# A change to a kernel

A Trainium2 kernel in raw Bass. Each change is traced through the code before it is run; then its result is given, and at the end why.

## The inputs

From the reference program:

~~~python
D_MODEL = 1024
BATCH = 1
SEQ = 256
DEPTH = 2
DEC_BATCH = 8
DEC_SEQ = 4
PAST_LEN = 256
PAGE_SIZE = 128
HEAD_DIM = 64
H_A = 8
H_B = 8
MIX_W_EVEN = (H_A + H_B) * HEAD_DIM
DIL_PATTERNS = ((128, 1), (512, 4), (2048, 16))
WINDOW_MAX = 2048
DIL_Q_BLOCK = 64
SB_Q_BLOCK = 128
SB_BIAS_INIT = -6.0
H_C = 4
DK_C = 128
DV_C = 128
H_D = 16
P_D = 64
N_D = 64
G_D = 4
D_INNER_D = H_D * P_D
CONV_W = 4
CONV_DIM = D_INNER_D + 2 * G_D * N_D
MIX_W_ODD = H_C * DV_C + D_INNER_D
IN_W_ODD = 2 * H_C * DK_C + 2 * H_C * DV_C + D_INNER_D + CONV_DIM + H_D
CHUNK = 64
D_FF = 2816
N_EXPERTS = 8
TOP_K = 2
D_FF_E = 3584
N_EVEN = (DEPTH + 1) // 2
N_ODD = DEPTH // 2
EPS = 1e-6
kernel_name = 'hybrid_dilated_stickbreak_hgrn2_mamba2_step'
~~~

The reference program's inputs, by name, type and shape:

~~~text
x_prompt: float32 [1, 256, 1024]
x_sample: float32 [8, 4, 1024]
cache_win_k: float32 [8, 1, 256, 8, 64]
cache_win_v: float32 [8, 1, 256, 8, 64]
cache_sb_k: float32 [20, 1, 128, 8, 64]
cache_sb_v: float32 [20, 1, 128, 8, 64]
page_table: int32 [8, 2]
state_hgrn: float32 [8, 1, 4, 128, 128]
state_ssm: float32 [8, 1, 16, 64, 64]
state_conv: float32 [8, 1, 3, 1536]
norm_mix_even: float32 [1, 1024]
w_in_even: float32 [1, 1024, 3072]
w_out_even: float32 [1, 1024, 1024]
sb_bias: float32 [1, 8]
norm_ffn_even: float32 [1, 1024]
w1_ffn: float32 [1, 1024, 2816]
w3_ffn: float32 [1, 1024, 2816]
w2_ffn: float32 [1, 2816, 1024]
norm_mix_odd: float32 [1, 1024]
w_in_odd: float32 [1, 1024, 4624]
hgrn_lb_logits: float32 [2, 512]
hgrn_gain: float32 [1, 512]
conv_w: float32 [1, 4, 1536]
conv_b: float32 [1, 1536]
dt_bias: float32 [1, 16]
a_log: float32 [1, 16]
d_skip: float32 [1, 16]
ssm_gain: float32 [1, 1024]
w_out_odd: float32 [1, 1536, 1024]
norm_ffn_odd: float32 [1, 1024]
w_router: float32 [1, 1024, 8]
we1: float32 [1, 8, 1024, 3584]
we3: float32 [1, 8, 1024, 3584]
we2: float32 [1, 8, 3584, 1024]
norm_final: float32 [1024]
~~~

## The kernel

This version passes the check below. Parts that the changes do not touch are left out, as marked.

~~~python
from contextlib import ExitStack, nullcontext
import concourse.bass as bass
import numpy as np
from concourse import mybir
F32 = mybir.dt.float32
F32R = mybir.dt.float32r
I32 = mybir.dt.int32
ALU = mybir.AluOpType
ACT = mybir.ActivationFunctionType
AX = mybir.AxisListType.X
P = 128
D = 1024
DC = D // P
TP = 256
NB, NT = 8, 4
TS = NB * NT
T = TP + TS
TILES = ((0, P), (P, P), (TP, TS))
# ... lines 19 to 27 left out
NE = 8
FE = 3584
FEC = FE // P
EPS = 1e-6
# ... lines 32 to 35 left out
CAP = 96
GROUP = 32
# ... lines 38 to 46 left out
IN_ODD_BLOCKS = (6, 7, 8, 9, 1, 0, 3, 4, 5, 2)
# ... lines 48 to 96 left out
    core = {k: np.asarray(v, np.float32) for k, v in c.items()}
# ... lines 98 to 131 left out
    at, out = 0, {}
# ... lines 133 to 136 left out
class Count:
    def __init__(self, sem):
        self.sem, self.total, self.base = sem, 0, 0
    def up(self, by=1):
        self.total += by
        return self.sem, by
    def at(self, n):
        assert self.base + n > 0
        return self.sem, self.base + n
    def all(self):
        return self.sem, self.total
class Kernel:
    def __init__(self, nc, ctx, ins, outs, core, attn):
        self.nc, self.ins, self.outs = nc, ins, outs
# ... lines 151 to 154 left out
        self.ps = ctx.enter_context(nc.psum_tensor("ps", [P, 8, 512], F32))
        self.residual = self.sb(ctx, "residual", [P, DC, T])
        self.act = self.sb(ctx, "act", [P, DC, T])
        self.core = self.sb(ctx, "core", [P, self.core_n])
# ... lines 159 to 175 left out
    def count(self, name):
        if name not in self.counts:
            self.counts[name] = Count(self.ctx.enter_context(self.nc.semaphore(name)))
        return self.counts[name]
# ... lines 180 to 183 left out
    def warm(self, pe, bank, times):
        for _ in range(times):
            pe.matmul(self.ps[:, bank, 0:T], self.const("ident"), self.ones_wide[:, :], start=True, stop=True)
    def const(self, name):
        a, b = self.core_at[name]
        return self.core[:, a:b]
# ... lines 190 to 192 left out
    def weight_blocks(self):
        i = self.ins
        cols = lambda w, a, n: (w[0].rearrange("(k p) n -> p k n", p=P)[:, :, a:a + n], "cols", n)
        rows = lambda w, a, n: (w[0].rearrange("(k p) n -> p k n", p=P)[:, a:a + n, :], "rows", n)
# ... lines 197 to 211 left out
    def stream(self, sp, upto):
        for n in range(self.issued, min(upto, len(self.blocks))):
# ... lines 214 to 218 left out
            if how == "pair":
                for w, name in enumerate(("w1_ffn", "w3_ffn")):
                    part = self.ins[name][0].rearrange("(k p) n -> p k n", p=P)[:, :, 256 * src:256 * src + 256]
# ... lines 222 to 228 left out
class LateNorm:
    def __init__(self, k, gain, parts, rstd, lead=0):
        self.k, self.parts, self.rstd, self.first, self.lead = k, parts, rstd, VEC[gain], lead
        self.rounded, self.rest = k.count("x_rounded"), k.count("x_rest")
        self.squared, self.folded, self.summed = k.count("squared"), k.count("sq"), k.count("sum")
# ... lines 234 to 245 left out
    def square(self, act):
        for n in range(2):
            at = slice(4 * n, 4 * n + 4)
            act.activation(self.k.act[:, at, :], self.k.residual[:, at, :], ACT.Square).then_inc(*self.squared.up())
    def fold(self, dve):
        sq = self.k.act
        dve.wait_ge(*self.squared.at(2))
        for n in (4, 2, 1):
            dve.tensor_tensor(sq[:, 0:n, :], sq[:, 0:n, :], sq[:, n:2 * n, :], ALU.add).then_inc(*self.folded.up())
            if n > 1:
                dve.wait_ge(*self.folded.at(3 - n // 2))
    def sum(self, pe, bank):
        pe.wait_ge(*self.folded.at(3))
        pe.matmul(self.k.ps[:, bank, 0:T], self.k.const("ones"), self.k.act[:, 0, :], start=True, stop=True).then_inc(*self.summed.up())
    def take_mean(self, dve, bank):
        dve.wait_ge(*self.summed.at(1))
        dve.tensor_scalar(self.rstd[:, :], self.k.ps[:, bank, 0:T], 1.0 / D, EPS, ALU.mult, ALU.add).then_inc(*self.mean.up())
# ... lines 263 to 302 left out
        at = slice(2 * n, 2 * n + 2)
# ... lines 304 to 314 left out
        for n, bank in enumerate(banks):
# ... lines 316 to 324 left out
class Split:
# ... lines 326 to 336 left out
        for h, (n, _, _, _) in enumerate(self.halves):
# ... lines 338 to 352 left out
    def round_hi(self, act, h):
        if h >= len(self.halves):
            return
        n, first, raw, _ = self.halves[h]
# ... lines 357 to 360 left out
        act.copy(self.view(self.hi, h), raw).then_inc(*self.hi_done.up())
# ... lines 362 to 367 left out
    def products(self, pe, out, h, cols, rows, x, first, last, source=None, lo_at=None):
# ... lines 369 to 381 left out
class RouterHead:
    def __init__(self, k, work, early_up):
        self.k, self.early_up = k, early_up
        flat = k.act[:, :, :].rearrange("p c t -> p (c t)")
        self.rows = [flat[:, 0:D], flat[:, D:2 * D]]
        self.wr = flat[:, 2 * D:2 * D + 64].rearrange("p (c e) -> p c e", c=DC)
        self.lg = flat[:, 2 * D + 64:2 * D + 88].rearrange("p (i e) -> p i e", i=3)
# ... lines 389 to 395 stand in the diff
        self.part_scored, self.part_kept, self.kept, self.chose = (k.count(x) for x in ("scored_s", "copied_s", "keys_copied_dve", "weighed_s"))
        at = k.core_at["ssd_past"][0]
        self.last_gain = k.core[:, at:at + D]
        self.gain_of_quarter = k.core[:, at + D:at + D + 256]
        self.wr_in, self.weighted, self.scored, self.turned, self.added, self.step = (k.count(n) for n in (
            "late_in", "weighted", "scored", "turned", "residual_added", "dve_step"))
    def turned_at(self, i, u):
        return self.k.ps[0:TILES[i][1], 1 + 3 * u + i, :]
    def load(self, sp):
        k = self.k
        sp.dma_start(self.wr, k.ins["w_router"][0].rearrange("(c p) e -> p c e", p=P)).then_inc(*self.wr_in.up(16))
        sp.dma_start(self.gain, k.ins["norm_ffn_odd"][0].unsqueeze(0).broadcast_to([P, D])).then_inc(*self.gains_in.up(16))
        sp.dma_start(self.last_gain, k.ins["norm_final"].unsqueeze(0).broadcast_to([P, D])).then_inc(*self.gains_in.up(16))
        for q in range(4):
            src = k.ins["norm_ffn_odd"][0].rearrange("(c q r) -> q c r", q=4, r=GROUP)[q:q + 1]
            sp.dma_start(self.gain_of_quarter[GROUP * q:GROUP * q + GROUP, :].rearrange("p (c r) -> p c r", c=DC), src.broadcast_to([GROUP, DC, GROUP]))\
              .then_inc(*self.gains_in.up(16))
        for c in range(EARLY_UP):
            sp.dma_start(self.early_up[:, UP_COLS * c:UP_COLS * c + UP_COLS], up_block(k, slice(0, 1), 0, "we1", c)).then_inc(k.count(f"up_loaded{c}").sem, 16)
# ... lines 415 to 421 stand in the diff
        dve.tensor_tensor(self.wr, self.wr, gain, ALU.mult).then_inc(*self.weighted.up())
    def score(self, pe, c):
        k = self.k
        if c == 0:
            pe.wait_ge(*self.weighted.at(1))
        pe.wait_ge(*self.added.at(c + 1))
        mm = pe.matmul(k.ps[0:NE, 0, 0:T], self.wr[:, c, :], k.residual[:, c, :], start=c == 0, stop=c == DC - 2)
        if c == DC - 2:
            mm.then_inc(*self.part_scored.up())
# ... lines 431 to 444 stand in the diff
        for i, (a, n) in enumerate(TILES):
            mm = pe.transpose(self.turned_at(i, c // 4)[:, P * (c % 4):P * (c % 4) + P], k.residual[:, c, a:a + n], k.const("ident"))
        if c % 4 == 3:
# ... lines 448 to 484 stand in the diff
        dve.wait_ge(*self.step.all())
# ... lines 486 to 491 stand in the diff
        then(dve.tensor_tensor(eq[:, :, :, :], other, mine, ALU.is_equal))
        earlier = k.const("earlier_expert").rearrange("p (e f) -> p e f", e=NE).unsqueeze(1).broadcast_to([P, 3, NE, NE])
        then(dve.tensor_tensor(eq[:, :, :, :], eq[:, :, :, :], earlier, ALU.mult))
        then(dve.tensor_tensor(gt[:, :, :, :], gt[:, :, :, :], eq[:, :, :, :], ALU.add))
        then(dve.tensor_reduce(chosen[:, :, :], gt[:, :, :, :], AX, ALU.add))
        valid = k.const("valid").rearrange("p (i e) -> p i e", i=3)
        dve.scalar_tensor_tensor(chosen[:, :, :], chosen[:, :, :], 2.0, valid, ALU.is_lt, ALU.mult).then_inc(*self.chose.up())
def gemm_rows(k, tag, first, total, x, source=None, norm=None, head=None, weights=None, hidden=None, late=None, within=None):
    half_done, added = k.count("row_half_done"), k.count("residual_added")
# ... lines 501 to 503 left out
    with ExitStack() as s:
# ... lines 505 to 512 left out
        with k.stage(within) as block:
# ... lines 514 to 546 left out
            def _(act):
                for h in range(len(halves)):
# ... lines 549 to 552 left out
                    if norm and h == 0:
                        norm.roots(act, source.sum_banks)
                        for p in range(EARLY_PIECES, PIECES):
                            act.copy(piece(sp_.view(sp_.hi, 0), p), piece(halves[0][2], p)).then_inc(*sp_.hi_done.up())
                    elif h >= sp_.made:
                        sp_.round_hi(act, h)
                    if hidden and h == 1:
# ... lines 560 to 565 stand in the diff
                        act.wait_ge(*added.at(m + 1))
                        late.round_chunk(act, m, k.residual[:, m, :])
            @block.vector
            def _(dve):
# ... lines 570 to 588 left out
                if head:
                    head.weigh(dve)
                for m in range(DC):
# ... lines 592 to 597 stand in the diff
            late.lead = -in_time
def copy(eng, out, in_):
    return eng.copy(out, in_) if eng.engine == mybir.EngineType.Activation else eng.tensor_copy(out, in_)
def stage_load_qkv(k, qkv, keys, bias, bias8, pages):
    nc, ins = k.nc, k.ins
# ... lines 603 to 606 left out
    with ExitStack() as s:
        tok = k.sb(s, "tok", [P, 3, D])
        rows = k.sb(s, "rows", [P, P])
        parts = parts_of(k, s, "_qkv", DC)
        rstd = k.sb(s, "rstd_qkv", [P, T])
        const_in, vec_in, x_in, x_late, second_in = (k.count(n) for n in ("const_in", "vec_in", "x_in", "rows_in", "late_in"))
        turned, copied, vec_ready = k.count("turned"), k.count("copied"), k.count("first_ready")
# ... lines 614 to 617 left out
        with k.stage() as block:
            sp_.start()
            @block.sync
            def _(sp):
# ... lines 622 to 626 left out
                sp.dma_start(tok[:, 0:2, 512:D], prompt[:, :, 512:D]).then_inc(*x_late.up(16))
# ... lines 628 to 640 left out
            def _(pe):
                def turn(c):
                    if c >= 6:
                        pe.wait_ge(*copied.at(c - 5))
                        pe.wait_ge(*norm.rest.at(c - 5))
                    for i, (a, n) in enumerate(TILES):
                        mm = pe.transpose(k.ps[:, bank_of(c), a:a + n], tok[0:n, i, P * c:P * c + P], ident[0:n, 0:n])
                    mm.then_inc(*turned.up())
# ... lines 649 to 652 left out
                ident = k.const("ident")
# ... lines 654 to 711 left out
            def _(dve):
# ... lines 713 to 716 left out
                def keep(c):
                    dve.wait_ge(*norm.rounded.at(c + 1))
                    dve.tensor_copy(k.residual[:, c, :], k.ps[:, bank_of(c), 0:T]).then_inc(*copied.up())
# ... lines 720 to 747 left out
def stage_attention(k, qkv, v_tokens, k_tokens, keys, soft0, prob, x, own, bias, bias8, pages):
# ... lines 749 to 751 left out
    W_S = PAST + TS
    with ExitStack() as s:
# ... lines 754 to 769 left out
        scored, taken, z_ready, exped, shifted, weighed, turned, copied, mixed, out = (k.count(n) for n in (
            "scored", "scores_taken", "z_ready", "exped", "shifted", "weighed", "turned", "copied", "mixed", "mixed_out"))
        copied_late, scaled, summed = k.count("copied_odd"), k.count("scaled"), k.count("summed")
        placed, keys_turned, scored_s, z_ready_s, exped_s, shifted_s, weighed_s, turned_s, copied_s, mixed_s, masked_s, collected_s, out_s = (k.count(n) for n in (
# ... lines 774 to 786 left out
        with k.stage() as block:
# ... lines 788 to 827 left out
            def _(pe):
                ident = k.const("ident")
# ... lines 830 to 838 left out
                def scores(i):
# ... lines 840 to 850 left out
                def turn(i):
                    if i == 0:
                        pe.wait_ge(*weighed.at(1))
                        for eng in range(2):
                            pe.wait_ge(*kv_copied[eng].at(6))
                    if i >= 1:
                        pe.wait_ge(*copied.at(i))
                    if i >= 3:
                        pe.wait_ge(*copied_late.at(sum(steps[n][1] for n in range(i))))
                    if i >= 1:
                        pe.wait_ge(*weighed.at(i + 1))
                    for kt in range(steps[i][1] + 1):
                        for j in range(4):
                            mm = pe.transpose(k.ps[:, 2 + kt, P * j:P * j + P], prob[:, i % 2, j, P * kt:P * kt + P], ident)
                    mm.then_inc(*turned.up())
# ... lines 866 to 876 left out
                def mix(i):
# ... lines 878 to 888 left out
                    for kt, j in [(kt, j) for pair in ((0, 2), (1, 3)) for kt in range(t + 1) for j in pair]:
                        h, r = 2 * (4 * m + 2 * g + j % 2) + j // 2, HD * (j // 2)
                        mm = pe.matmul(k.ps[r:r + HD, 4, P * (j % 2):P * (j % 2) + P],
                                       v_tokens[:, kt, HD * h:HD * h + HD], probT[:, kt, j, :], start=kt == 0, stop=kt == t,
                                       skip_group_check=True)
# ... lines 894 to 1004 left out
                def then(ins, sig=dve_step):
                    ins.then_inc(*sig.up())
                    dve.wait_ge(*sig.all())
# ... lines 1008 to 1189 left out
                def then(ins, sig=act_step):
                    ins.then_inc(*sig.up())
                    act.wait_ge(*sig.all())
# ... lines 1193 to 1341 left out
    done, added = k.count("product_done"), k.count("residual_added")
# ... lines 1343 to 1388 left out
        self.rounded, self.rest, self.before = k.count("rounded"), k.count("rest"), 0
# ... lines 1390 to 1475 left out
    hidden.before = FC - 1
Q, F_, V, G, Z, X, DT = 0, 4, 8, 12, 16, 24, 36
# ... lines 1478 to 1483 left out
    dt_block, halves, x, rstd, SUM, HELD = IN_ODD_BLOCKS.index(9), in_odd_halves(k), norm.parts, norm.rstd, 6, -norm.lead
# ... lines 1485 to 1492 left out
    par_in, raw_ready, log_ready, a_ready, dt_done, sums, ended, diffed = (k.count("d_" + n) for n in (
        "par_in", "raw", "log", "a", "dt", "sums", "ended", "diff"))
    act_step, dve_step = k.count("act_step"), k.count("dve_step")
    acum, wend = dta["acum"], dta["wend"]
    f, keep = proj[:, F_:F_ + 4, :], hg["k"]
# ... lines 1498 to 1578 left out
                def then(ins):
                    ins.then_inc(*act_step.up())
                    act.wait_ge(*act_step.all())
# ... lines 1582 to 1638 left out
                def then(ins, sig=dve_step):
                    ins.then_inc(*sig.up())
                    dve.wait_ge(*sig.all())
# ... lines 1642 to 1735 left out
def stage_hgrn(k, proj, hg, mixed_out, dt, dta, par):
# ... lines 1737 to 1744 left out
    with ExitStack() as s:
# ... lines 1746 to 1761 left out
        sq, rs = k0, q0
# ... lines 1763 to 1793 left out
        SIDE, SUM = (6, 7, 4, 2, 6, 7, 6, 7), (3, 5, 4)
# ... lines 1795 to 1827 left out
                def then(ins, sig=dve_step):
                    ins.then_inc(*sig.up())
                    dve.wait_ge(*sig.all())
# ... lines 1831 to 1916 left out
                def square(n):
                    dst = (prompt_of(sq)[:, 0:512], prompt_of(sq)[:, 512:1024], sample_of(sq))[n]
                    act.wait_ge(*n_["y_dot"].at(n + 1))
                    act.activation(dst, k.ps[:, n, 0:dst.shape[1]], ACT.Square, scale=P ** -0.5).then_inc(*n_["sq"].up())
# ... lines 1921 to 2104 left out
                def sum_squares(n):
                    src = (prompt_of(sq)[:, 0:512], prompt_of(sq)[:, 512:1024], sample_of(sq))[n]
                    pe.wait_ge(*n_["sq"].at(n + 1))
                    if n:
                        pe.wait_ge(*n_["kd_copied"].at(1 + n))
                    pe.matmul(k.ps[:, SUM[n], 0:src.shape[1]], k.const("ones"), src, start=True, stop=True).then_inc(*n_["sum"].up())
# ... lines 2111 to 2144 left out
    rows = dta["rows_dram"].ap()[4 * n:4 * n + 4, :].unsqueeze(0).broadcast_to([P, 4, TP])
    sp.dma_start(dta["rows"][:, n % 2, :, :], rows).then_inc(*landed.up(16))
    dta["rows_in"].append(landed.all())
def stage_ssd(k, proj, xc, dta, mixed_out, source):
    dtt, at_s, rows, rows_s, ebc = (dta[x] for x in ("tok", "tok_s", "rows", "rows_s", "ebc"))
    first_out = 4
    dve_step = k.count("dve_step")
    with ExitStack() as s:
# ... lines 2153 to 2185 left out
        with k.stage() as block:
# ... lines 2187 to 2201 left out
            def _(pe):
# ... lines 2203 to 2250 left out
                def sum_squares(g):
                    pe.wait_ge(*n_["sq"].at(2 * g + 3))
                    if g == 0:
                        pe.wait_ge(*ys_done.at(1))
                    if g == 1:
                        pe.wait_ge(*n_["statep"].at(1))
                    if g >= 2:
                        pe.wait_ge(*n_["root"].at(2 * g - 3))
                    for u in range(2):
                        mm = pe.matmul(k.ps[:, SUM_BANKS[g], 0:T], k.const("ones"), dta["sq"][:, 2 * g + u, :], start=u == 0, stop=u == 1)
                    mm.then_inc(*n_["sum"].up())
# ... lines 2262 to 2285 left out
                for q in range(4):
                    for J in range(2):
                        r = half(q // 2)
                        mm = pe.matmul(k.ps[quarter(q), 3 + q // 2, TS * J:TS * J + TS], xc[r, 8 + J, TP:T], xc[r, 10 + J, TP:T], start=True, stop=True,
                                       skip_group_check=True)
# ... lines 2291 to 2342 left out
            def _(dve):
                def then(ins, sig=dve_step):
                    ins.then_inc(*sig.up())
                    dve.wait_ge(*sig.all())
                def score(j):
                    m = dec[j % 4]
                    dve.wait_ge(*n_["exp"].at(j + 1))
                    dve.tensor_tensor(m[:, :, :], m[:, :, :], gm[:, j // 2, :].unsqueeze(1).broadcast_to([P, 2, 384]), ALU.mult)\
                       .then_inc(*n_["scores"].up())
# ... lines 2352 to 2376 left out
                dve.tensor_tensor(by_skip[:, :, :], k.const("ident").unsqueeze(1).broadcast_to([P, 8, P]),
                                  dta["skip"][:, :].unsqueeze(2).broadcast_to([P, 8, P]), ALU.mult).then_inc(*skip_made.up())
# ... lines 2379 to 2403 left out
                for par in range(2):
                    r, step = half(par), 2 * TS + NT
# ... lines 2406 to 2456 left out
            def _(act):
# ... lines 2458 to 2474 left out
                def square(j):
                    act.wait_ge(*n_["y_taken"].at(j + 1))
                    act.activation(dta["sq"][:, j, 0:TP], mixed_out[:, first_out + j, 0:TP], ACT.Square).then_inc(*n_["sq"].up())
# ... lines 2478 to 2544 left out
    at = r % DOWN_SLOTS
# ... lines 2546 to 2552 left out
def stage_experts(k, moe, head, within):
# ... lines 2554 to 2556 left out
    I = ITEMS
    raw, table, pick = (moe[x] for x in ("raw", "table", "pick"))
    lg, chosen, sums = head.lg, head.chosen, head.sums
    with ExitStack() as s:
# ... lines 2561 to 2564 left out
        tail = k.sb(s, "tail_rows", [TS, D])
        stat = k.sb(s, "row_stat", [P, 3, 2])
        tok = k.sb(s, "xn_tokens", [P, 3, D])
        rows = [head.rows[0], head.rows[1], tail[:, :]]
        first = [tok[0:n, i, :] for i, (_, n) in enumerate(TILES)]
        slots = k.sb(s, "slots", [P, CAP])
        at_first = k.sb(s, "at_first", [P, 3, CAP])
        rstd = k.sb(s, "rstd_tokens", [P, 3])
# ... lines 2573 to 2575 left out
        rank = k.sb(s, "rank", [P, 3, NE])
        spot = k.sb(s, "spot", [P, 2, 3, NE])
        spot0 = k.sb(s, "first_spot", [P, 3])
# ... lines 2579 to 2601 left out
        down_loaded = [k.count(f"down_loaded{c}").sem for c in range(DOWN_SLOTS)]
        vals_in, rows_in, added, squared, ready, rooted, done, stored = (k.count(x) for x in (
            "vals_in", "rows_in", "residual_added", "squared", "mean", "root", "normed", "stored"))
# ... lines 2605 to 2610 stand in the diff
            return eng.value_load(table[0:1, ITEMS + 1:ITEMS + 2], min_val=NE - 1, max_val=MAX_ITEMS - 1)
        def homes_of(i):
            n = TILES[i][1]
            at = k.ps[:, 6, 256 * i:256 * i + 256] if i < 2 else k.ps[:, 7, 512 - 2 * TS:512]
# ... lines 2615 to 2620 stand in the diff
            def _(sp):
                def free_up(i, b):
                    sp.wait_ge(up_used, i * UP + (b - UP_SLOTS + 2))
# ... lines 2624 to 2637 left out
                def expert(i):
                    return bass.ds(sp.value_load(table[0:1, bass.ds(i, 1)], min_val=0, max_val=NE - 1), 1)
                late = range(DOWN_SLOTS, DOWN)
                e = slice(0, 1)
                sp.wait_ge(*head.all_read)
# ... lines 2643 to 2649 stand in the diff
                for r in range(FIRST_DOWNS, DOWN_SLOTS):
                    load_down(k, sp, moe, e, r)
                sp.wait_ge(*tabled.at(1))
# ... lines 2653 to 2674 left out
                for i, (a, n) in enumerate(TILES):
                    sp.wait_ge(*done.at(i + 1))
                    dst = k.outs[0][0, a:a + n, :] if i < 2 else k.outs[1].rearrange("b t d -> (b t) d")
                    sp.dma_start(dst, rows[i]).then_inc(*stored.up(16))
                sp.wait_ge(*stored.at(96))
            @block.gpsimd
            def _(pool):
# ... lines 2682 to 2688 left out
                with pool.Fori(0, last) as i:
                    turn, taken = pool.compute_val(i + 1), pool.compute_val(i + 2)
                    placed = [pool.compute_val(i * 48 + 16), pool.compute_val(i * 48 + 32)]
                    pool.wait_ge(*xn_in)
                    pool.wait_ge(pick_ready, turn)
                    gather(k, pool, moe, moe["pick_now"])
                    pool.wait_ge(*xn_in)
                    pool.wait_ge(y_copied, turn)
# ... lines 2697 to 2702 left out
                                                bass.IndirectOffsetOnAxis(moe["home_now"][:, g:g + 1], 0), y[:, g, :], None).then_inc(y_stored, 16)
            @block.tensor
            def _(pe):
# ... lines 2706 to 2714 stand in the diff
                            pe.wait_ge(up_loaded[c], 16)
                            block_of = head.early_up[:, UP_COLS * c:UP_COLS * c + UP_COLS].rearrange("p (q n) -> p q n", q=4)
                            for q in range(4):
                                mm = pe.matmul(k.ps[32 * q:32 * q + 32, g, 0:FW], xg[:, c, g, :], block_of[:, q, :],
# ... lines 2719 to 2727 stand in the diff
                        open_item()
                    else:
                        pe.wait_ge(xg_ready, i + 1)
# ... lines 2731 to 2759 left out
                def find():
                    pe.wait_ge(*slotted.at(4))
# ... lines 2762 to 2765 left out
                    mm.then_inc(*found.up())
# ... lines 2767 to 2771 left out
                def combine():
# ... lines 2773 to 2775 left out
                    for i, (a, n) in enumerate(TILES):
                        if i == 2:
                            pe.wait_ge(*added.at(7))
                        for g in range(3):
                            for q in range(4):
# ... lines 2781 to 2802 stand in the diff
                pe.wait_ge(*tabled.at(1))
                last = n_before_last(pe)
                with pe.Fori(NE - 2, last) as i:
# ... lines 2806 to 2809 left out
            def _(dve):
# ... lines 2811 to 2814 left out
                def then(ins, sig=dve_step):
                    ins.then_inc(*sig.up())
                    dve.wait_ge(*sig.all())
                dve.memset(cum[:, 0:1], 0.0).then_inc(*dve_step.up())
# ... lines 2819 to 2837 stand in the diff
                    then(dve.tensor_tensor(raw[:, g, :], k.ps[:, (0, 2, 3)[g], 0:256], head.gain_of_quarter, ALU.mult))
                    ins = dve.transpose(xg[:, :, g, :], raw[:, g, :].rearrange("p (j r) -> p j r", r=GROUP))
# ... lines 2840 to 2849 stand in the diff
                then(dve.tensor_tensor_scan(cum[:, 1:NE + 1], k.ones_wide[:, 0:NE], cnt[:, :], 0.0, ALU.mult, ALU.add))
                then(dve.scalar_tensor_tensor(rank[:, :, :], cum[:, 0:NE].unsqueeze(1).broadcast_to([P, 3, NE]), float(CAP), rank[:, :, :], ALU.mult, ALU.add))
                dve.scalar_tensor_tensor(spot[:, 0, :, :], rank[:, :, :], -FAR, chosen[:, :, :], ALU.add, ALU.mult).then_inc(*dve_step.up())
                then(dve.scalar_tensor_tensor(spot[:, 1, :, :], rank[:, :, :], 1.0, chosen[:, :, :], ALU.add, ALU.mult))
                dve.tensor_reduce(home[:, 0, :], spot[:, 0, :, :], AX, ALU.min).then_inc(*dve_step.up())
# ... lines 2855 to 2867 left out
                dve.wait_ge(*dve_step.all())
# ... lines 2869 to 2871 left out
                dve.tensor_copy(ids[:, I:I + 1], cum[:, NE:NE + 1]).then_inc(*dve_step.up())
# ... lines 2873 to 2877 left out
                for i, (_, n) in enumerate(TILES):
                    for q in range(4):
                        quarter = lambda a: a.rearrange("p (c q r) -> p q c r", c=DC, q=4)[:, q, :, :]
                        dve.scalar_tensor_tensor(tok[0:n, i, 256 * q:256 * q + 256].rearrange("p (c r) -> p c r", c=DC), quarter(rows[i][0:n, :]),
                                                 rstd[0:n, i:i + 1], quarter(head.gain[0:n, :]), ALU.mult, ALU.mult).then_inc(*xn_made.up())
# ... lines 2883 to 2896 left out
                ident = k.const("ident").unsqueeze(1).broadcast_to([P, 3, P])
# ... lines 2898 to 2903 left out
                for g in range(3):
                    dve.scalar_tensor_tensor(own[:, g, 0:2 * P].rearrange("p (i t) -> p i t", i=2), both_of[:, 0], own_slot[:, g:g + 1],
                                             gate_of[:, 0:2 * P].rearrange("p (i t) -> p i t", i=2), ALU.is_equal, ALU.mult).then_inc(*own_made.up())
                    dve.scalar_tensor_tensor(own[:, g, 2 * P:T], homes_of(2)[:, 0], own_slot[:, g:g + 1],
                                             gate_of[:, 2 * P:T], ALU.is_equal, ALU.mult).then_inc(*own_made.up())
# ... lines 2909 to 2911 left out
                def multiply(i):
                    for n in range(2):
# ... lines 2914 to 2917 left out
                        dve.transpose(hidT[:, JN * n:JN * n + JN, :, :].rearrange("p j g t -> p g j t"),
                                      hid[:, :, :].rearrange("p g (r j) -> p g j r", r=GROUP)).then_inc(hid_turned, 1)
# ... lines 2920 to 2926 left out
                for j, (_, n) in enumerate(TILES):
                    if j == 0:
                        dve.wait_ge(*vals_in.at(48))
                    dve.scalar_tensor_tensor(rows[j], first[j], moe["gate"][0:n, 0, j:j + 1], rows[j], ALU.mult, ALU.add)\
                       .then_inc(*added.up())
                dve.wait_ge(*added.at(3))
                dve.wait_ge(*rows_in.at(48))
                for j, (_, n) in enumerate(TILES):
                    dve.scalar_tensor_tensor(rows[j], second[j], moe["gate"][0:n, 1, j:j + 1], rows[j], ALU.mult, ALU.add)\
                       .then_inc(*added.up())
                dve.wait_ge(*added.at(6))
                def add_last(j):
                    n = TILES[j][1]
                    by_quarter = rows[j].rearrange("p (q n) -> p q n", q=4)
                    dve.wait_ge(*combined.at(j + 1))
# ... lines 2942 to 2948 stand in the diff
                    dve.wait_ge(*rooted.at(2 * j + 2))
                    dve.scalar_tensor_tensor(rows[j], rows[j], stat[0:n, j, 1:2], head.last_gain[0:n, :], ALU.mult, ALU.mult)\
# ... lines 2951 to 2957 left out
                mean(2)
                scale(1)
# ... lines 2960 to 2974 stand in the diff
                    act.wait_ge(*xn_made.at(4 * i + 4))
                    act.dma_start(moe["xn_dram"].ap()[a:a + n, :], tok[0:n, i, :]).then_inc(*stored.up(16))
# ... lines 2977 to 2985 left out
                def copy_y(i):
                    act.wait_ge(down_used, i * DOWN + (DOWN + DOWN_SLOTS))
                    act.copy(y[:, 0:2, :], k.ps[:, 6, :].rearrange("p (g d) -> p g d", g=2)).then_inc(y_copied, 1)
                    act.copy(y[:, 2, :], k.ps[:, 7, 0:256]).then_inc(item_taken, 1)
# ... lines 2990 to 2997 left out
                def square(j):
                    n = TILES[j][1]
                    act.wait_ge(*added.at(6 + j + 1))
                    act.activation(first[j], rows[j], ACT.Square, accum_out=stat[0:n, j, 0:1]).then_inc(*squared.up())
                def root(j):
                    n = TILES[j][1]
                    act.wait_ge(*ready.at(j + 1))
                    act.activation(stat[0:n, j, 1:2], stat[0:n, j, 0:1], ACT.Ln).then_inc(*rooted.up())
# ... lines 3006 to 3013 left out
def program(nc, ins, outs, core, attn):
    with ExitStack() as ctx:
        k = Kernel(nc, ctx, ins, outs, core, attn)
        with ExitStack() as early:
# ... lines 3018 to 3046 left out
            rstd = k.sb(dense, "rstd_dense", [P, T], **right)
# ... lines 3048 to 3055 left out
            with ExitStack() as s:
# ... lines 3057 to 3063 left out
                dta = {"acum": acum, "wend": wend, "tok": k.sb(s, "dt_tokens", [P, 2, 48]),
                       "skip": k.sb(s, "skip", [P, 8]), "sq": k.act, "tok_s": k.sb(s, "dt_samples", [P, 3, 2, 2]), "rows_in": [],
                       "rows_dram": nc.dram_tensor("decay_rows", [HM, TP], F32), "rows_s_dram": nc.dram_tensor("decay_rows_s", [HM, TS], F32)}
# ... lines 3067 to 3074 left out
                dta["rows"] = k.sb(s, "decay_rows_all", [P, 2, 4, TP])
# ... lines 3076 to 3085 left out
                with ExitStack() as c:
# ... lines 3087 to 3093 left out
                    head = RouterHead(k, dta["rows"][:, :, :, :].rearrange("p a b t -> p (a b t)"), flat)
                    last_block = ctx.enter_context(k.stage())
                    gemm_rows(k, "_out_odd", 35, 12, None, source, GroupNorm(k, mixed_out[:, 4:12, :], k.act[:, 0:4, :]), head, weights, within=last_block)
        with ExitStack() as s:
            moe = {"raw": k.sb(s, "item_raw", [P, 3, 256]),
# ... lines 3099 to 3101 left out
                   "xn_dram": nc.dram_tensor("xn_rows", [T, D], F32), "y_dram": nc.dram_tensor("y_rows", [2 * T + CAP, D], F32)}
# ... lines 3103 to 3111 left out
def kernel(**inputs):
# ... lines 3113 to 3117 left out
    core, attn = shape_constants()
    arrays, ins, outs = {}, {}, []
# ... lines 3120 to 3125 left out
        ins[name] = nc.dram_tensor(f"in_{name}_dram", a.shape, _mybir.dt.from_np(a.dtype), kind="ExternalInput").ap()
    for i, shape in enumerate(_OUTS):
        outs.append(nc.dram_tensor(f"out_{i}_dram", shape, F32, kind="ExternalOutput").ap())
# ... lines 3129 to 3131 left out
~~~

## The check

Each version is built for the chip and then run in the instruction-level simulator with its race detector on. The run must end, and the outputs must be finite and agree with the reference within bounds. A version can fail by a data race, a semaphore race, a deadlock, NaN or inf, wrong values, a read of memory that it has not written, or a refusal by the build. The simulator fills memory that was never written with NaN and refuses most reads of bytes that still belong to an earlier tile.

## Change 1, to the kernel above

~~~diff
--- before.py
+++ after.py
@@ -389,7 +389,8 @@
         self.chosen = flat[:, 2 * D + 88:2 * D + 112].rearrange("p (i e) -> p i e", i=3)
         self.sums = flat[:, 2 * D + 112:2 * D + 118].rearrange("p (u i) -> p u i", u=2)
         self.gt, self.eq = (work[:, 192 * n:192 * n + 192].rearrange("p (i e f) -> p i e f", i=3, e=NE) for n in range(2))
-        self.junk = [work[:, n:n + 512] for n in (512, 1024, 1536)]
+        self.sq = [work[:, n:n + T] for n in (512, 1024, 1536)]
+        self.folded, self.summed = k.count("sq"), k.count("sum")
         self.turned_here = []
         self.part = work[0:NE, 0:T]
         self.squared, self.gain, self.gains_in = k.count("squared"), k.const("head_pair"), k.count("x_in")
@@ -415,7 +416,7 @@
         self.gains_here = self.gains_in.at(96)
     def weigh(self, dve):
         gain = self.k.vec[:, VEC["norm_ffn_odd"]:VEC["norm_ffn_odd"] + DC].unsqueeze(2).broadcast_to([P, DC, NE])
-        dve.memset(self.sums, 0.0).then_inc(*self.step.up())
+        dve.memset(self.sums, 1.0).then_inc(*self.step.up())
         dve.memset(self.lg, 0.0).then_inc(*self.step.up())
         self.sums_clear = self.step.all()
         dve.wait_ge(*self.wr_in.at(16))
@@ -431,14 +432,23 @@
             self.part_here = self.part_scored.all()
     def finish_scores(self, pe):
         k = self.k
+        pe.wait_ge(*self.added.at(DC))
+        scores = [k.ps[0:n, 0, T + NE * i:T + NE * i + NE] for i, (_, n) in enumerate(TILES)]
+        for i, (a, n) in enumerate(TILES):
+            pe.matmul(scores[i], k.residual[:, DC - 1, a:a + n], self.wr[:, DC - 1, :], start=i == 0, stop=False, skip_group_check=True)
         pe.wait_ge(*self.part_kept.at(1))
-        pe.wait_ge(*self.added.at(DC))
         for i, (a, n) in enumerate(TILES):
-            out = k.ps[0:n, 0, T + NE * i:T + NE * i + NE]
-            pe.matmul(out, self.part[:, a:a + n], k.const("ident")[0:NE, 0:NE], start=i == 0, stop=False, skip_group_check=True)
-            mm = pe.matmul(out, k.residual[:, DC - 1, a:a + n], self.wr[:, DC - 1, :], start=False, stop=True, skip_group_check=True)
+            mm = pe.matmul(scores[i], self.part[:, a:a + n], k.const("ident")[0:NE, 0:NE], start=False, stop=True, skip_group_check=True)
         mm.then_inc(*self.scored.up())
         self.scores_here = self.scored.all()
+    def sum_at(self, i):
+        return self.k.ps[0:TILES[i][1], 7, T + 64 + i:T + 65 + i]
+    def sum_squares(self, pe):
+        pe.wait_ge(*self.folded.at(DC - 1))
+        for i, (a, n) in enumerate(TILES):
+            mm = pe.matmul(self.sum_at(i), self.sq[0][:, a:a + n], self.k.const("ones")[:, 0:1], start=i == 0, stop=i == 2, skip_group_check=True)
+        mm.then_inc(*self.summed.up())
+        self.sums_here = self.summed.all()
     def turn(self, pe, c):
         k = self.k
         pe.wait_ge(*self.added.at(max(c, 3 if c < 4 else 6) + 1))
@@ -448,37 +458,32 @@
             mm.then_inc(*self.turned.up())
             self.turned_here.append(self.turned.all())
     def follow(self, pe, m):
-        if m < DC - 1:
-            return
-        for c in range(5):
-            self.score(pe, c)
-        for c in range(4):
-            self.turn(pe, c)
-        self.score(pe, 5)
-        self.score(pe, 6)
-        for c in range(4, DC - 1):
-            self.turn(pe, c)
-        self.finish_scores(pe)
-        self.turn(pe, DC - 1)
-        self.k.warm(pe, 7, 5)
-    def square(self, act, u):
-        if u == 0:
-            act.wait_ge(*self.sums_clear)
-        for i, (_, n) in enumerate(TILES):
-            act.wait_ge(*self.turned_here[u])
-            if u:
-                act.wait_ge(*self.squared.at(i + 1))
-            act.activation(self.junk[i][0:n, :], self.turned_at(i, u), ACT.Square, accum_out=self.sums[0:n, u, i:i + 1]).then_inc(*self.squared.up())
+        if m:
+            self.score(pe, m - 1)
+        if m == DC - 1:
+            self.finish_scores(pe)
+            self.sum_squares(pe)
+    def square(self, act, c):
+        act.wait_ge(*self.added.at(c + 1))
+        if c > 2:
+            act.wait_ge(*self.folded.at(c - 2))
+        act.activation(self.sq[0 if c == 0 else 1 + c % 2], self.k.residual[:, c, :], ACT.Square).then_inc(*self.squared.up())
+    def fold(self, dve, c):
+        dve.wait_ge(*self.squared.at(c + 1))
+        if c > 1:
+            dve.wait_ge(*self.folded.at(c - 1))
+        if c:
+            dve.tensor_tensor(self.sq[0], self.sq[0], self.sq[1 + c % 2], ALU.add).then_inc(*self.folded.up())
     def keep_part(self, dve):
         dve.wait_ge(*self.part_here)
         dve.tensor_copy(self.part, self.k.ps[0:NE, 0, 0:T]).then_inc(*self.part_kept.up())
-    def keep(self, dve):
-        dve.wait_ge(*self.turned_here[0])
-        for i in range(2):
-            dve.wait_ge(*self.squared.at(i + 1))
-            dve.tensor_copy(self.rows[i][:, 0:512], self.turned_at(i, 0)).then_inc(*self.kept.up())
-    def choose(self, dve):
-        k, lg, gt, eq, chosen = self.k, self.lg, self.gt, self.eq, self.chosen
+    def take_mean(self, dve, averaged):
+        dve.wait_ge(*self.sums_here)
+        both = self.k.ps[:, 7, T + 64:T + 66]
+        dve.tensor_scalar(self.sums[:, 0, 0:2], both, 1.0 / D, EPS, ALU.mult, ALU.add).then_inc(*averaged.up())
+        dve.tensor_scalar(self.sums[0:TS, 0, 2:3], self.sum_at(2), 1.0 / D, EPS, ALU.mult, ALU.add).then_inc(*averaged.up())
+    def choose_first(self, dve, chose_first):
+        k, lg = self.k, self.lg
         def then(ins):
             ins.then_inc(*self.step.up())
             dve.wait_ge(*self.step.all())
@@ -486,6 +491,16 @@
         dve.wait_ge(*self.scores_here)
         dve.tensor_copy(lg[0:TS, 2, :], k.ps[0:TS, 0, T + 16:T + 24]).then_inc(*self.step.up())
         then(dve.tensor_copy(lg[:, 0:2, :], k.ps[:, 0, T:T + 16].rearrange("p (i e) -> p i e", i=2)))
+        above, n_above = self.gt[:, :, 0, :], self.eq[:, 0, 0, 0:3]
+        then(dve.tensor_tensor(above, lg[:, :, :], lg[:, :, 0:1].broadcast_to([P, 3, NE]), ALU.is_gt))
+        then(dve.tensor_reduce(n_above, above, AX, ALU.add))
+        valid = k.const("valid").rearrange("p (i e) -> p i e", i=3)
+        dve.scalar_tensor_tensor(self.chosen[:, :, 0], n_above, 2.0, valid[:, :, 0], ALU.is_lt, ALU.mult).then_inc(*chose_first.up())
+    def choose(self, dve):
+        k, lg, gt, eq, chosen = self.k, self.lg, self.gt, self.eq, self.chosen
+        def then(ins):
+            ins.then_inc(*self.step.up())
+            dve.wait_ge(*self.step.all())
         other = lg[:, :, :].unsqueeze(2).broadcast_to([P, 3, NE, NE])
         mine = lg[:, :, :].unsqueeze(3).broadcast_to([P, 3, NE, NE])
         dve.tensor_tensor(gt[:, :, :, :], other, mine, ALU.is_gt).then_inc(*self.step.up())
@@ -560,6 +575,9 @@
                         hidden.gate(act, total - 1)
                         hidden.round(act, total - 1)
                         act.preload_act_table_set(LOG_EXP)
+                if head:
+                    for m in range(DC):
+                        head.square(act, m)
                 if late:
                     sp_.round_hi(act, last + 1)
                     for m in range(in_time):
@@ -592,6 +610,8 @@
                     dve.wait_ge(*half_done.at(last + m + 1))
                     dve.tensor_tensor(k.residual[:, m, :], k.residual[:, m, :], k.ps[:, m, 0:T],
                                       ALU.add).then_inc(*added.up())
+                    if head and 1 <= m < DC - 1:
+                        head.fold(dve, m - 1)
                     if late and 1 <= m <= in_time:
                         late.take_chunk(dve, m - 1, k.residual[:, m - 1, :])
         if late:
@@ -2605,6 +2625,7 @@
         copied, averaged, inverted, exp_in, exped, ranked, counted, slotted, found = (k.count(x) for x in (
             "copied", "scaled", "weighed", "diff", "exped", "ranked", "past_placed", "slotted", "found"))
         half_x, tabled, xn_made, dve_step = (k.count(x) for x in ("placed", "taps", "tokens_copied", "dve_step"))
+        chose_first = k.count("shifted_s")
         cleared, zeros_in, diagonal, spread, own_made, combined = (k.count(x) for x in (
             "zeroed", "keys_in0", "turned_s", "mixed_s", "masked_s", "mixed"))
         def n_before_last(eng):
@@ -2615,6 +2636,7 @@
             return at.rearrange("p (u t) -> p u t", u=2)
         both_of = k.ps[:, 6, :].rearrange("p (i u t) -> p u i t", i=2, u=2)
         ranks = k.ps[:, 7, T:T + 24].rearrange("p (i e) -> p i e", i=3)
+        first_ranks = k.ps[:, 0, T + 32:T + 35]
         with k.stage(within) as block:
             xn_in = stored.at(48)
             @block.sync
@@ -2643,7 +2665,6 @@
                 for r in range(FIRST_DOWNS):
                     load_down(k, sp, moe, e, r)
                 sp.wait_ge(*head.chose.at(1))
-                sp.wait_ge(*head.squared.at(6))
                 for b in range(EARLY_UP, UP_SLOTS):
                     load_up(k, sp, moe, e, b)
                 ups(0, e, range(UP_SLOTS, UP))
@@ -2706,9 +2727,10 @@
                 def open_item():
                     pe.wait_ge(silu_done, 1)
                     for g in range(3):
-                        if g == 0:
-                            pe.wait_ge(*half_x.at(3))
+                        if g < 2:
+                            pe.wait_ge(*half_x.at(g + 1))
                         if g == 2:
+                            rank_all()
                             count()
                             pe.wait_ge(xg_ready, 1)
                         for c in range(2):
@@ -2719,9 +2741,19 @@
                                                start=c == 0, stop=False, skip_group_check=True)
                             if g == 2:
                                 mm.then_inc(up_used, 1)
+                def rank_first():
+                    pe.wait_ge(*chose_first.at(1))
+                    pe.matmul(first_ranks[:, :], k.const("before"), chosen[:, :, 0], start=True, stop=False, skip_group_check=True)
+                    pe.matmul(first_ranks[:, 1:3], k.const("ones"), chosen[:, 0:1, 0].broadcast_to([P, 2]), start=False, stop=False, skip_group_check=True)
+                    pe.matmul(first_ranks[:, 2:3], k.const("ones"), chosen[:, 1, 0:1], start=False, stop=True, skip_group_check=True).then_inc(*ranked.up())
+                def rank_all():
+                    pe.wait_ge(*head.chose.at(1))
+                    pe.matmul(ranks[:, :, :], k.const("before"), chosen[:, :, :], start=True, stop=False, skip_group_check=True)
+                    pe.matmul(ranks[:, 1:3, :], k.const("ones"), chosen[:, 0:1, :].broadcast_to([P, 2, NE]), start=False, stop=False, skip_group_check=True)
+                    pe.matmul(ranks[:, 2, :], k.const("ones"), chosen[:, 1, :], start=False, stop=True, skip_group_check=True)
                 def count():
                     for i in range(3):
-                        mm = pe.matmul(k.ps[:, 7, T + 32:T + 32 + NE], k.const("ones"), chosen[:, i, :], start=i == 0, stop=i == 2)
+                        mm = pe.matmul(k.ps[:, 7, T + 32:T + 32 + NE], k.const("ones"), chosen[:, i, :], start=False, stop=i == 2, skip_group_check=True)
                     mm.then_inc(*counted.up())
                 def item(i, opening=False):
                     if opening:
@@ -2781,22 +2813,25 @@
                                 mm = pe.matmul(k.ps[0:n, 4 * (i % 2) + q, 0:256], own[32 * q:32 * q + 32, g, a:a + n], y[32 * q:32 * q + 32, g, :],
                                                start=g == 0, stop=g == 2)
                         mm.then_inc(*combined.up())
-                pe.wait_ge(*head.chose.at(1))
-                pe.matmul(ranks[:, :, :], k.const("before"), chosen[:, :, :], start=True, stop=False, skip_group_check=True)
-                pe.matmul(ranks[:, 1:3, :], k.const("ones"), chosen[:, 0:1, :].broadcast_to([P, 2, NE]), start=False, stop=False, skip_group_check=True)
-                pe.matmul(ranks[:, 2, :], k.const("ones"), chosen[:, 1, :], start=False, stop=True, skip_group_check=True).then_inc(*ranked.up())
-                k.warm(pe, 1, 2)
+                head.turn(pe, 0)
+                head.turn(pe, 1)
+                rank_first()
+                for c in range(2, DC):
+                    head.turn(pe, c)
                 pe.wait_ge(*slotted.at(3))
-                for g in range(3):
-                    for i, (_, n) in enumerate(TILES):
-                        if g == 0:
-                            pe.wait_ge(*(head.kept.at(3), copied.at(2), copied.at(3))[i])
-                        by_quarter = rows[i][0:n, :].rearrange("p (c q r) -> p q c r", c=DC, q=4)
-                        for q in range(4):
-                            out = k.ps[32 * q:32 * q + 32, (0, 2, 3)[g], 0:256].rearrange("p (c r) -> p c r", c=DC)
-                            mm = pe.matmul(out, at_first[0:n, i, GROUP * g:GROUP * g + GROUP], by_quarter[:, q, :, :],
-                                           start=i == 0, stop=i == 2, skip_group_check=True)
-                    mm.then_inc(*found.up())
+                for u in range(2):
+                    for g in range(3):
+                        for i in (1, 2, 0):
+                            n = TILES[i][1]
+                            if g == 0:
+                                pe.wait_ge(*((copied.at(3), copied.at(1), copied.at(2)), (head.kept.at(1), copied.at(4), copied.at(5)))[u][i])
+                            by_quarter = rows[i][0:n, 512 * u:512 * u + 512].rearrange("p (c q r) -> p q c r", c=4, q=4)
+                            for q in range(4):
+                                out = k.ps[32 * q:32 * q + 32, (0, 2, 3)[g], 128 * u:128 * u + 128].rearrange("p (c r) -> p c r", c=4)
+                                mm = pe.matmul(out, at_first[0:n, i, GROUP * g:GROUP * g + GROUP], by_quarter[:, q, :, :],
+                                               start=u == 0 and i == 1, stop=u == 1 and i == 0, skip_group_check=True)
+                        if u:
+                            mm.then_inc(*found.up())
                 item(0, True)
                 for i in range(1, NE - 2):
                     item(i)
@@ -2819,19 +2854,18 @@
                 ones = k.ones_wide[:, 0:CAP]
                 dve.tensor_tensor_scan(slots[:, :], ones, ones, 0.0, ALU.mult, ALU.add).then_inc(*dve_step.up())
                 head.keep_part(dve)
-                head.keep(dve)
-                head.choose(dve)
-                dve.wait_ge(*head.squared.at(6))
-                then(dve.tensor_tensor(rstd[:, :], sums[:, 0, :], sums[:, 1, :], ALU.add))
-                dve.tensor_scalar(rstd[:, :], rstd[:, :], 1.0 / D, EPS, ALU.mult, ALU.add).then_inc(*averaged.up())
+                head.fold(dve, DC - 2)
+                head.fold(dve, DC - 1)
+                head.choose_first(dve, chose_first)
+                head.take_mean(dve, averaged)
+                dve.wait_ge(*ranked.at(1))
+                then(dve.scalar_tensor_tensor(spot0[:, :], first_ranks, 1.0, chosen[:, :, 0], ALU.add, ALU.mult))
+                dve.wait_ge(*inverted.at(2))
+                for i in range(3):
+                    dve.tensor_scalar(at_first[:, i, :], slots[:, :], spot0[:, i:i + 1], rstd[:, i:i + 1], ALU.is_equal, ALU.mult).then_inc(*slotted.up())
                 dve.wait_ge(*head.turned_here[1])
                 dve.tensor_copy(rows[0][:, 512:D], head.turned_at(0, 1)).then_inc(*head.kept.up())
-                dve.wait_ge(*ranked.at(1))
-                then(dve.scalar_tensor_tensor(spot0[:, :], ranks[:, :, 0], 1.0, chosen[:, :, 0], ALU.add, ALU.mult))
-                dve.wait_ge(*inverted.at(2))
-                for i in range(3):
-                    dve.tensor_scalar(at_first[:, i, :], slots[:, :], spot0[:, i:i + 1], rstd[:, i:i + 1], ALU.is_equal, ALU.mult)                       .then_inc(*slotted.up())
-                dve.tensor_copy(rank[:, :, :], ranks).then_inc(*half_x.up())
+                head.choose(dve)
                 dve.wait_ge(*head.gains_here)
                 for g in range(3):
                     dve.wait_ge(*found.at(g + 1))
@@ -2840,10 +2874,11 @@
                     if g < 2:
                         ins.then_inc(*half_x.up())
                     else:
-                        dve.wait_ge(*half_x.at(3))
+                        dve.wait_ge(*half_x.at(2))
                         ins.then_inc(xg_ready, 1)
                 dve.memset(y[:, :, :], 0.0).then_inc(*cleared.up())
                 dve.wait_ge(*counted.at(1))
+                then(dve.tensor_copy(rank[:, :, :], ranks))
                 count = k.ps[:, 7, T + 32:T + 32 + NE]
                 then(dve.tensor_scalar(cnt[:, :], count, float(CAP), 1.0, ALU.is_gt, ALU.add))
                 then(dve.scalar_tensor_tensor(cnt[:, :], count, 2.0 * CAP, cnt[:, :], ALU.is_gt, ALU.add))
@@ -2942,7 +2977,7 @@
                     dve.tensor_tensor(by_quarter, k.ps[0:n, 4 * (j % 2):4 * (j % 2) + 4, 0:256], by_quarter, ALU.add).then_inc(*added.up())
                 def mean(j):
                     n = TILES[j][1]
-                    dve.wait_ge(*squared.at(6 + j + 1))
+                    dve.wait_ge(*squared.at(DC + j + 1))
                     dve.tensor_scalar(stat[0:n, j, 0:1], stat[0:n, j, 0:1], 1.0 / D, EPS, ALU.mult, ALU.add).then_inc(*ready.up())
                 def scale(j):
                     n = TILES[j][1]
@@ -2960,15 +2995,14 @@
                 scale(2)
             @block.scalar
             def _(act):
-                head.square(act, 0)
-                act.copy(tail[:, 0:512], head.turned_at(2, 0)).then_inc(*copied.up())
-                head.square(act, 1)
-                act.copy(rows[1][:, 512:D], head.turned_at(1, 1)).then_inc(*copied.up())
-                act.wait_ge(*averaged.at(1))
-                act.activation(rstd[:, :], rstd[:, :], ACT.Ln).then_inc(*inverted.up())
+                act.wait_ge(*averaged.at(2))
+                act.activation(rstd[:, :], sums[:, 0, :], ACT.Ln).then_inc(*inverted.up())
                 act.wait_ge(*inverted.at(1))
                 act.activation(rstd[:, :], rstd[:, :], ACT.Exp, scale=-0.5).then_inc(*inverted.up())
-                act.copy(rows[2][:, 512:D], head.turned_at(2, 1)).then_inc(*copied.up())
+                for u, those in enumerate(((1, 2, 0), (1, 2))):
+                    act.wait_ge(*head.turned_here[u])
+                    for i in those:
+                        act.copy(rows[i][:, 512 * u:512 * u + 512], head.turned_at(i, u)).then_inc(*copied.up())
                 act.wait_ge(*exp_in.at(1))
                 act.activation(gate[:, :, :], gate[:, :, :], ACT.Exp).then_inc(*exped.up())
                 for i, (a, n) in enumerate(TILES):
~~~

### Trace

1. Hunks in order.
- `RouterHead.__init__`: `junk` becomes three `sq` buffers of T=288 columns at work columns 512, 1024 and 1536; counts "sq" and "sum" are added.
- `weigh`: `sums` is filled with 1.0.
- `finish_scores`: the three residual matmuls into bank 0 move ahead of `pe.wait_ge(*self.part_kept.at(1))`.
- `sum_squares` is new and writes bank 7, columns 352 to 354.
- `follow`: scores are spread over m, and the turns leave.
- `square`/`fold` now work per chunk. `take_mean` and `choose_first` are new.
- `gemm_rows`: ACT squares and DVE folds are added.
- Experts: count "shifted_s", `first_ranks` in bank 0 columns 320 to 322, one SP wait dropped, `half_x` renumbered, `rank_first`/`rank_all`, `count` without start, turns and two-half finds in PE, DVE reordered, `mean` counting from DC, ACT copies reordered.

2. `sq` ring. `square(c)` writes `self.sq[0 if c == 0 else 1 + c % 2]`. c=1 takes sq[2], c=2 takes sq[1], and c=3 takes sq[2] after `folded.at(1)`, which is fold(1), the reader of sq[2]. c=7 takes sq[2] after folded 5, again the right reader. The sums reach 7 folds, which `self.folded.at(DC - 1)` asks for. The last column is 1536+288=1824, under 2048. The ring is sound as numbered.

3. Bank 7 flags. `sum_squares` starts with i=0 on 128 partitions, clearing the bank; i=1 and i=2 overwrite their own columns. `rank_all` starts again, so `count` with `start=False` finds cleared bits at T+32, overwrites for i=0 and adds for i=1 and 2. The Trainium skill's PSUM page states exactly this bit behaviour. The arithmetic holds.

4. `finish_scores`, bank 0. The PE sequence at m=7 is score(6), `pe.wait_ge(*self.added.at(DC))`, then
`pe.matmul(scores[i], k.residual[:, DC - 1, a:a + n], ..., start=i == 0, stop=False, ...)`,
writing bank 0 columns 288 to 311 on up to 128 partitions. Only afterwards comes `pe.wait_ge(*self.part_kept.at(1))`.

The DVE side is `dve.wait_ge(*self.part_here)` and then `dve.tensor_copy(self.part, self.k.ps[0:NE, 0, 0:T])`, a read of bank 0 on partitions 0 to 7. `part_here` is raised by score c=6, before these matmuls. Does anything order the copy against them?
- PE has waited for added 8, which DVE raises at its last residual add; `keep_part` follows that add, after a memset and the `slots` scan.
- DVE has waited only for score(6).
- The one edge from copy to PE, `part_kept`, now sits after the three matmuls.

So the matmul writes and the copy share bank 0, quadrant 0, and neither waits for the other. Columns are disjoint, but the PSUM page says that a TensorE write and a VectorE read of one bank and quadrant collide whatever the columns. Both sides become ready around added 8: three fp32 matmuls with fresh 128-column weights on PE, a few short instructions then the copy on DVE. Before the change `part_kept` came first and closed this.

5. Does the passing code treat a bank as the unit? In `keep(c)`, DVE waits for `norm.rounded` before copying a bank, and the old `head.keep` waited for `squared.at(i + 1)` before a copy of the bank ACT was reading. Those are reads against reads, where bytes alone need no order. The bank rule is therefore respected elsewhere, and step 4 breaks it.

6. Counts across the stage boundary. `Count.at` adds `base`; where `base` is set is left out. Experts uses `added.at(3)` and `added.at(6 + j + 1)` on "residual_added", which `gemm_rows` has already raised eight times in the same block. With no new base these waits would be met at once and ACT would square `rows[j]` before its last add. The passing code thus implies a base raised by 8 for experts. The captured `part_here`, `turned_here` and `gains_here` fit that.

Now `head.turn(pe, 0)` is issued in experts with `self.added.at(4)`, hence 12. DVE's ninth `added` comes after `found`, which needs these turns. Likewise `head.fold(dve, DC - 2)` waits for `squared.at(7)`: if "squared" is rebased too, that is 15 with 8+3 increments in all. A hang follows by this inference, though the setting line is unseen. It sits behind `head.keep_part(dve)` in DVE order.

7. Find and copies. ACT raises `copied` for rows 1, 2, 0, then 1, 2. The waits select copied 1, 2, 3 for i=1, 2, 0 and copied 4, 5 and kept 1 in the second half. Banks 2 and 3 are written only at g=1 and 2, after copied 3. The matches are exact.

8. `sp.wait_ge(*head.squared.at(6))` is removed. `chose` comes after `take_mean`, hence after `sum_squares` and every fold, so readers of the work area are done before `load_up`. The remaining wait covers it.

9. `choose_first` scratch. `above` lies at columns 0 to 7, 64 to 71 and 128 to 135, over `part`; `scores_here` follows PE's reads of `part`. `n_above` at 192 is clear of it. `sums` keeps 1.0 on partitions 32 and up of column 2, so `Ln` reads written, positive data after `averaged.at(2)`. Nothing is left open there.

10. `half_x` and bank 7 reads. `open_item` waits half_x 1 for g=0 and 2 for g=1; DVE raises two. `ranks` is copied after `counted`, and bank 7 is next written by `find`, which waits for `slotted` 4, raised by DVE later. DVE order closes this one.

11. Weighing. The bank 0 conflict of step 4 is unordered on every schedule and is met as DVE reaches `keep_part`, before the waits of step 6. The hang of step 6 ranks second, since it is later in DVE order and rests on a base that is inferred. The forecast is a data race by PSUM bank conflict between the early score matmuls and the copy of the partial scores.

Verdict before the run: it fails with a data race (chance of passing: 8 in 100).

### Result

The version failed with a data race.

~~~text
PsumBankConflict: PSUM bank conflict (core 0): DVE READ(ps) and the earlier PE WRITE(ps) both use PSUM bank 0, partitions 0-31, and nothing orders them: the earlier instruction is PE instruction #4470 and engine DVE is only synchronized with PE instructions through #4468.
Prior Instruction I-8110 :  PE Matmult out=[dt.float32@ps_set+296:[[4096, 128], [1, 8]]] in=[dt.float32@act_set+2104:[[2304, 128], [1, 8]], dt.float32@residual_set+2144:[[2304, 128], [1, 128]]] start_tensor_calc=False stop_tensor_calc=False tile_size=(128, 128) tile_position=(0, 0) 
Current Instruction I-15439 : DVE TensorCopy wait:S[scored_s]>=6 out=[dt.float32@decay_rows_all_set:[[2048, 8], [1, 288]]] in=[dt.float32@ps_set:[[4096, 8], [1, 288]]]  update:S[copied_s]++1
~~~

## Trying a fix

Step 4 found this: DVE's `TensorCopy` from `ps`, waiting for `scored_s` 6, is `keep_part`; PE #4470, out at `ps_set+296`, is the i=1 residual matmul in `finish_scores`. DVE knew PE only through #4468. `part_kept` must precede all three residual matmuls again.

~~~diff
--- before.py
+++ after.py
@@ -433,9 +433,9 @@
     def finish_scores(self, pe):
         k = self.k
+        pe.wait_ge(*self.part_kept.at(1))
         pe.wait_ge(*self.added.at(DC))
         scores = [k.ps[0:n, 0, T + NE * i:T + NE * i + NE] for i, (_, n) in enumerate(TILES)]
         for i, (a, n) in enumerate(TILES):
             pe.matmul(scores[i], k.residual[:, DC - 1, a:a + n], self.wr[:, DC - 1, :], start=i == 0, stop=False, skip_group_check=True)
-        pe.wait_ge(*self.part_kept.at(1))
         for i, (a, n) in enumerate(TILES):
             mm = pe.matmul(scores[i], self.part[:, a:a + n], k.const("ident")[0:NE, 0:NE], start=False, stop=True, skip_group_check=True)
~~~

The copy follows score(6), and every later write to bank 0 now follows the copy, so both orders are closed. DVE reaches `keep_part` without needing the matmuls held back, so no cycle is added. The main risk is step 6: if the experts stage rebases all counts, `fold(dve, DC - 2)` waits for a square count that never arrives. That hidden deadlock is more likely than a pass. Chance of passing: 22 in 100.

The patched version deadlocked.

~~~text
DeadlockException: Deadlock detected!
simulate(): machine quiescent with 25 timeline(s) still parked — deadlock:
  core 0 I-15441: parked on SemWait { wait: SyncWait { sync_type: semaphore, id: 114, ant_name: Some("squared"), wait_mode: sem_ge_imm, wait_value: Some(21), wait_reg: None }, receive_overhead_ns: 11 }
  core 0 I-15702: parked on SemWait { wait: SyncWait { sync_type: semaphore, id: 139, ant_name: Some("scaled"), wait_mode: sem_ge_imm, wait_value: Some(59), wait_reg: None }, receive_overhead_ns: 8 }
  core 0 I-15704: parked on DeviceAcquire { device: Engine { engine: Activation, component: WAIT_STAGE }, role: OTHER, parts: DeviceParts { mask: 65535, mode: 0 } }
  core 0 I-15706: parked on DeviceAcquire { device: Engine { engine: Activation, component: WAIT_STAGE }, role: OTHER, parts: DeviceParts { mask: 65535, mode: 0 } }
[cut]
~~~

### A second try, on top of the first

The first try's bank conflict is gone; the deadlock it hid, forecast in step 6, now shows. DVE is parked on `squared` 21, which fits `squared.at(7)` in `head.fold(dve, DC - 2)` over a base of 14. ACT's eight squares belong to the `gemm_rows` stage, so they are already inside the likely rebased count, which can gain only three more after DVE passes. ACT's wait for `scaled` 59 is `averaged.at(2)`, behind `take_mean`, hence a consequence. The rest of the message is cut. The same slip stands in the other waits moved across the stage: `added` in `turn`, `folded` in `fold`, and `DC + j + 1` in `mean`. Waits used across stages must be computed in `gemm_rows`, as `part_here` is; `mean` must count only the three experts squares.

~~~diff
--- before.py
+++ after.py
@@ -417,4 +417,6 @@
     def weigh(self, dve):
         gain = self.k.vec[:, VEC["norm_ffn_odd"]:VEC["norm_ffn_odd"] + DC].unsqueeze(2).broadcast_to([P, DC, NE])
+        self.squares_here = [self.squared.at(c + 1) for c in range(DC)]
+        self.folds_here = [self.folded.at(c + 1) for c in range(DC - 1)]
         dve.memset(self.sums, 1.0).then_inc(*self.step.up())
         dve.memset(self.lg, 0.0).then_inc(*self.step.up())
@@ -434,5 +436,6 @@
         k = self.k
         pe.wait_ge(*self.part_kept.at(1))
-        pe.wait_ge(*self.added.at(DC))
+        self.added_here = self.added.at(DC)
+        pe.wait_ge(*self.added_here)
         scores = [k.ps[0:n, 0, T + NE * i:T + NE * i + NE] for i, (_, n) in enumerate(TILES)]
         for i, (a, n) in enumerate(TILES):
@@ -452,5 +455,5 @@
     def turn(self, pe, c):
         k = self.k
-        pe.wait_ge(*self.added.at(max(c, 3 if c < 4 else 6) + 1))
+        pe.wait_ge(*self.added_here)
         for i, (a, n) in enumerate(TILES):
             mm = pe.transpose(self.turned_at(i, c // 4)[:, P * (c % 4):P * (c % 4) + P], k.residual[:, c, a:a + n], k.const("ident"))
@@ -470,7 +473,7 @@
         act.activation(self.sq[0 if c == 0 else 1 + c % 2], self.k.residual[:, c, :], ACT.Square).then_inc(*self.squared.up())
     def fold(self, dve, c):
-        dve.wait_ge(*self.squared.at(c + 1))
+        dve.wait_ge(*self.squares_here[c])
         if c > 1:
-            dve.wait_ge(*self.folded.at(c - 1))
+            dve.wait_ge(*self.folds_here[c - 2])
         if c:
             dve.tensor_tensor(self.sq[0], self.sq[0], self.sq[1 + c % 2], ALU.add).then_inc(*self.folded.up())
@@ -2978,5 +2981,5 @@
                 def mean(j):
                     n = TILES[j][1]
-                    dve.wait_ge(*squared.at(DC + j + 1))
+                    dve.wait_ge(*squared.at(j + 1))
                     dve.tensor_scalar(stat[0:n, j, 0:1], stat[0:n, j, 0:1], 1.0 / D, EPS, ALU.mult, ALU.add).then_inc(*ready.up())
                 def scale(j):
~~~

The folds now wait for the squares and folds of the stage that issued them, `turn` waits for the eight residual adds PE already awaited, and `mean` waits for experts squares 1 to 3. `weigh` precedes the first fold, so the lists exist. The base rule rests on left-out code but fits the value 21. The remaining risk is a bank or buffer order in the reworked experts code, which no run has yet passed through. Chance of passing: 66 in 100.

The patched version passed the check.

The patched version passed the check and was not run on a chip. It cures both faults: the copy again precedes every write of `finish_scores`, and the folds wait for counts that arrive. It gives up the three residual matmuls ahead of `part_kept`. The `turn` and `mean` hunks were not tested alone. The second try lists `mean` among the waits moved across the stage, but that wait stayed in the experts stage; change 1 raised its number to count squares that are now issued in `gemm_rows`. The rebase rests on left-out lines; `squared` 21 with eight squares issued, and the pass, support it.

## Why change 1 failed

The rule that decides the first fault is the PSUM page's: accesses of two engines must be kept apart by bank and quadrant, not by address, so disjoint columns do not help. The kernel before change 1 put the `part_kept` wait ahead of every matmul of `finish_scores`.

The second fault has its own rule. `Count.at(n)` returns `base + n` when the wait is emitted, while `up` raises `total`. A wait taken from `at` that crosses into a stage with a new base has to take its value from the base of the stage whose increments it counts. The experts stage emits `fold(6)` and `fold(7)`, but `gemm_rows` emits their squares. Before the change, the waits that crossed were kept in values such as `part_here` and `turned_here`.

On a chip the PSUM page gives `PSUM_COLLISION`, status 1004 and mostly wrong read data if the accesses overlap.

The trace in hindsight. Step 4 decided the first run, with the right pair of accesses and the missing edge.

Step 6 inferred the second fault from how `added` is used, and the first try's run bore it out for `squared`: DVE parked in the experts stage on a square count that cannot arrive. Its ranking behind the bank conflict in step 11 also held. Its wait in `turn` was mended in the same patch, so no run tested that part separately. The patched version takes these waits from `squares_here`, `folds_here` and `added_here`.

Step 9 is false in "`n_above` at 192 is clear of it": `part` is `work[0:NE, 0:T]`, columns 0 to 287, so 192 to 194 lie inside. The `scores_here` wait orders that overlap too, so no fault follows. Step 5 leaned partly on left-out lines. Step 4 is false in giving all three residual matmuls 128-column weights: the third has `n` of 32 and loads 32 columns. Step 6 is false in saying that without a new base all its waits would be met at once: `added.at(9)`, for j=2, would still need one experts add. Neither slip touches the forecast.

To carry over. When PSUM writes are moved ahead of a wait, check whether that wait also ordered another engine's access to the same bank and quadrant, even at disjoint columns. When work moves across a stage boundary, check which base each of its waits is counted from.
